# A change to a kernel

A Trainium2 kernel in raw Bass. Each change is traced through the code before it is run; then its result is given, and at the end why.

## The inputs

From the reference program:

~~~python
D_MODEL = 1024
BATCH = 1
SEQ = 512
DEPTH = 2
DEC_BATCH = 1
DEC_SEQ = 32
PAST_LEN = 256
CHUNK = 64
D_MIX = D_MODEL
D_POOL = D_MIX // 4
POOL_WINDOWS = (2, 4, 8, 16)
POOL_GROUP = D_POOL // len(POOL_WINDOWS)
POOL_HIST = max(POOL_WINDOWS) - 1
D_CONF = (D_MIX - D_POOL) // 2
CONF_WIDTH = 31
D_SC = D_MIX - D_POOL - D_CONF
SC_WIDTH = 3
D_IN = D_POOL + 2 * D_CONF + 3 * D_SC
PEER_HEADS = 8
PEER_NKEYS = 128
PEER_EXPERTS = PEER_NKEYS * PEER_NKEYS
PEER_TOPK = 16
PEER_DKEY = 128
PEER_DHALF = PEER_DKEY // 2
PEER_BLOCK = 128
EPS = 1e-6
kernel_name = 'hybrid_pool_conformer_shortconv_peer_step'
_drawn_inputs = setup_inputs
def setup_inputs(seed: int = 0) -> dict:
    key = jax.random.key(seed)
    ks = jax.random.split(key, 24)
    def nrm(k, shape, scale):
        return jax.random.normal(k, shape, jnp.float32) * scale
    return {
        'x_prompt': nrm(ks[0], (BATCH, SEQ, D_MODEL), 1.0),
        'x_sample': nrm(ks[1], (DEC_BATCH, DEC_SEQ, D_MODEL), 1.0),
        'state_pool': nrm(ks[2], (DEPTH, DEC_BATCH, POOL_HIST, D_POOL), 1.0),
        'state_dwconv': nrm(ks[3], (DEPTH, DEC_BATCH, CONF_WIDTH - 1, D_CONF), 0.5),
        'state_shortconv': nrm(ks[4], (DEPTH, DEC_BATCH, SC_WIDTH - 1, D_SC), 1.0),
        'g_mix': 1.0 + nrm(ks[5], (DEPTH, D_MODEL), 0.02),
        'w_in': nrm(ks[6], (DEPTH, D_MODEL, D_IN), D_MODEL ** -0.5),
        'w_pool': nrm(ks[7], (DEPTH, len(POOL_WINDOWS), POOL_GROUP, POOL_GROUP), POOL_GROUP ** -0.5),
        'pool_scale': 1.0 + nrm(ks[8], (DEPTH, D_POOL), 0.02),
        'w_dw': nrm(ks[9], (DEPTH, CONF_WIDTH, D_CONF), CONF_WIDTH ** -0.5),
        'b_dw': nrm(ks[10], (DEPTH, D_CONF), 0.02),
        'ln_g': 1.0 + nrm(ks[11], (DEPTH, D_CONF), 0.02),
        'ln_b': nrm(ks[12], (DEPTH, D_CONF), 0.02),
        'w_sc': nrm(ks[13], (DEPTH, SC_WIDTH, D_SC), SC_WIDTH ** -0.5),
        'w_out': nrm(ks[14], (DEPTH, D_MIX, D_MODEL), D_MIX ** -0.5),
        'g_ffn': 1.0 + nrm(ks[15], (DEPTH, D_MODEL), 0.02),
        'w_q': nrm(ks[16], (DEPTH, D_MODEL, PEER_HEADS * PEER_DKEY), D_MODEL ** -0.5),
        'sub_keys': nrm(ks[17], (DEPTH, PEER_HEADS, 2, PEER_NKEYS, PEER_DHALF), PEER_DHALF ** -0.5),
        'expert_u': nrm(ks[18], (DEPTH, PEER_EXPERTS, D_MODEL), D_MODEL ** -0.5),
        'expert_v': nrm(ks[19], (DEPTH, PEER_EXPERTS, D_MODEL), PEER_HEADS ** -0.5),
        'g_final': 1.0 + nrm(ks[20], (D_MODEL,), 0.02),
    }
def setup_inputs(seed=0):
    import zlib
    import numpy as np
    out = dict(_drawn_inputs(seed))
    spreads = {}
    factors = {'ln_b': 2.804, 'g_final': 2.953}
    for name, (base, spread) in spreads.items():
        noise = np.random.default_rng([zlib.crc32(name.encode()), seed]).standard_normal(out[name].shape)
        drawn = base * np.exp(spread * noise) if base else spread * noise
        out[name] = __import__('jax').numpy.asarray(drawn.astype(out[name].dtype))
    for name, factor in factors.items():
        out[name] = (out[name] * factor).astype(out[name].dtype)
    return out
~~~

## The kernel

This version passes the check below. Parts that the changes do not touch are left out, as marked.

~~~python
import math
from contextlib import ExitStack
import concourse.bass as bass
from concourse import mybir
ALU = mybir.AluOpType
ACT = mybir.ActivationFunctionType
AX = mybir.AxisListType
F32 = mybir.dt.float32
U32 = mybir.dt.uint32
I32 = mybir.dt.int32
P = 128
RING = 13
GROUP = 8
TICKS = 42
# ... lines 15 to 22 left out
QUARTERS = 4
QUARTERED = 2
GELU_AT = ((4, 6, 14, 27), (8, 16, 21, 27))
U_QUARTERS = ([8] * 4 + [16] * 2 + [6, 6, 1, 1, 1, 1, 8, 8] + [2] * 8 + [3, 3, 4, 3, 3],
              [4] * 8 + [2, 2, 2, 2, 8, 8, 4, 4] + [4, 6, 6, 8, 8] + [5, 5, 5, 6, 6, 5])
V_CLOSE = [2, 3, 3, 4, 4, 4] + [4] * 6 + [2] * 3
# ... lines 29 to 34 stand in the diff
V_WEIGHT = [4, 3, 3, 2, 3, 3, 3, 3, 6, 7, 7, 7, 6] + [2] * 11 + [3, 3, 3, 5] + [5] * 11 + [3, 3, 3]
V_ALONE = [2, 2, 2, 2, 3, 3, 3, 3, 7, 8, 7, 7, 5, 2, 3, 2, 3, 2, 4, 2, 2, 2, 2, 2, 6, 6, 2] + [4] * 8 + [2, 0, 4, 4, 2, 2, 2]
V_LATE = [3, 3, 3, 5] + [5] * 10 + [3, 3, 3]
# ... lines 38 to 58 stand in the diff
    SEQ, LS = A["x_prompt"].shape[1], A["x_sample"].shape[1]
    DP, DC, DSC = A["state_pool"].shape[3], A["state_dwconv"].shape[3], A["state_shortconv"].shape[3]
    HP, HC, HS = A["state_pool"].shape[2], A["state_dwconv"].shape[2], A["state_shortconv"].shape[2]
    NE = A["expert_u"].shape[1]
    HEADS, NK, DH = A["sub_keys"].shape[1], A["sub_keys"].shape[3], A["sub_keys"].shape[4]
    TOPK = 16
    KPICK = HEADS * TOPK
    DC8 = D // P
# ... lines 67 to 70 left out
    ITEMS = len(ORDER)
    COPIES = P // LS
    SPICK = KPICK // COPIES
# ... lines 74 to 79 stand in the diff
        return ORDER[m][1] == TILES - 1
    def first_tile(m):
        return ORDER[m][1] == 0
    def width(m):
        return LS if is_sample(m) else P
# ... lines 85 to 89 left out
        return sum(outputs_state(i) for i in range(m + 1))
    def samples(m):
        return sum(is_sample(i) for i in range(m + 1))
# ... lines 93 to 95 left out
        return sum(pairs(i) for i in range(m)) + pair + 1
    def upto(m, part=QUARTERS - 1):
        return QUARTERS + m if m else part + 1
    def weighed(m, part=QUARTERS - 1):
        return QUARTERS * m + part + 1 if m < QUARTERED else (QUARTERS - 1) * QUARTERED + m + 1
    def columns(m, part, quartered):
        return slice(SPICK * part, SPICK * (part + 1)) if m < quartered else slice(0, picks(m))
    def queried(m):
        return m + HEADS // 2
# ... lines 105 to 110 left out
    def share(weight, t0, t1, lo, hi, tick):
        if not t0 <= tick < t1:
            return range(0)
        whole = sum(weight[t0:t1])
        return range(*(lo + math.floor((hi - lo) * sum(weight[t0:t]) / whole + 1e-9) for t in (tick, tick + 1)))
# ... lines 116 to 127 stand in the diff
    def opening():
        first, second = ([key for tick in ticks for key in u_at(0, tick)] for ticks in (range(4), range(4, 6)))
# ... lines 130 to 138 stand in the diff
        engine.wait_ge(s_free[AT[key] % RING], AT[key] // RING + 1)
    def last_u(n):
        return "u", n, picks(n) - 1
    def last_v(v):
        return "v", v, width(v) - 1
# ... lines 144 to 148 left out
    def per_band(v):
        return width(v) // 4
    def bands(v):
# ... lines 152 to 158 stand in the diff
    assert [g for n in range(ITEMS + 1) for tick in range(TICKS) for g in groups_at(n, tick)] == GROUPS
    def ended(n, tick, ago):
        return [n] if QUARTERED <= n < ITEMS and tick == U_END[n] + ago else []
# ... lines 162 to 165 left out
    def sums_at(n, tick):
        return [(i, v) for i, (what, v, _, at) in enumerate(X_PLAN) if at == (n, tick) and what != "norm"]
    def norms_at(n, tick):
# ... lines 169 to 175 stand in the diff
        return moved(X_PLAN.index(next(x for x in X_PLAN if x[0] == "sum" and x[1] == v)) + 1)
    eu = A["expert_u"].rearrange("l e d -> (l e) d")
    ev = A["expert_v"].rearrange("l e d -> (l e) d")
    with ExitStack() as ctx:
        def sb(name, shape, dt=F32):
            return ctx.enter_context(nc.sbuf_tensor(name, shape, dt))
        def ps(name):
            return ctx.enter_context(nc.psum_tensor(name, [P, 1024], F32))
# ... lines 184 to 191 stand in the diff
        x_out = sb("x_out", [P, D])
        hT = sb("hT", [P, DC8, P])
        yT = hT
        xn = hT[:, :, :].rearrange("p c t -> p (c t)")
        work = sb("work", [P, 1440])
# ... lines 197 to 200 left out
        coefT = sb("coefT", [P, 2, P])
        ids = sb("ids", [P, KPICK], U32)
        idsT = sb("idsT", [P, 2, P], U32)
# ... lines 204 to 211 left out
        iota_f = sb("iota_f", [P, TOPK])
# ... lines 213 to 216 left out
        hsum = sb("hsum", [P, HEADS])
        rcnt = sb("rcnt", [P, CP, TOPK])
        eps = sb("eps", [P, 1])
# ... lines 220 to 225 stand in the diff
        FIRST_TAPS = HC + 1 - 8
        PARTS = ((0, 3), (3, 5), (5, 7), (7, 8))
        upper = work[:, 0:1024]
# ... lines 229 to 249 left out
        def laid_off(q):
            turn, o = divmod(LS - 1 + q, LS)
            return strip[:, LS * turn:LS * (turn + HALVES)].rearrange("p (s o) -> p s o", o=LS)[:, :, o]
        laid = laid_off(0)
# ... lines 254 to 259 stand in the diff
        p_conv = tri(psB[:, 0:384])
        p_mean, p_var = psB[:, 0:128], psB[:, 128:256]
        p_ya = tri(psB[:, 512:768])
        q0 = [tri(ps[:, o:o + 256]) for ps in (psB, psH) for o in (0, 512)]
        def scores0(pair, h, half, kept=False):
# ... lines 265 to 309 left out
        s_pC = sem("third_projection_made")
        s_mix = sem("x_projected_out")
        s_qry = sem("queries_made")
        s_sc2 = sem("last_scores_made")
# ... lines 314 to 353 left out
        s_h = sem("h_turned_back")
# ... lines 355 to 363 left out
        s_idsT = sem("turned_ids_ready")
        s_row = [sem(f"row_landed_{j}") for j in range(RING)]
        s_free = [sem(f"row_done_{j}") for j in range(RING)]
# ... lines 367 to 369 left out
        s_cT = sem("turned_coefficients_kept")
        s_strip = sem("coefficients_laid_out")
        s_xo = sem("x_out_loaded")
        s_yend = sem("sums_taken")
# ... lines 374 to 379 stand in the diff
        def rows_of(m):
            k = ORDER[m][1]
            return slice(k * P, k * P + width(m))
# ... lines 383 to 393 left out
        def _(sp):
            def load_params():
                for name, r, n in (("g_mix", 0, DC8), ("g_ffn", DC8, DC8), ("pool_scale", 2 * DC8, CP)):
                    sp.dma_start(rows[r:r + n, 1, 0:DEPTH * P].rearrange("c (l p) -> c l p", l=DEPTH),
                                 A[name].rearrange("l (c p) -> c l p", p=P)).then_inc(s_gn, 16)
                taps = rows[0:NCH, 0, 0:DEPTH * DC].rearrange("r (l c) -> r l c", l=DEPTH)
                for k, e in TAP_LOADS:
                    sp.dma_start(taps[TAP + k:TAP + e, :, :],
                                 A["w_dw"][:, k:e, :].rearrange("l r c -> r l c")).then_inc(s_prm, 16)
                sp.dma_start(taps[STAP:NCH, :, :], A["w_sc"].rearrange("l r c -> r l c")).then_inc(s_prm, 16)
                for name, r in (("b_dw", BIAS), ("ln_g", LNG), ("ln_b", LNB)):
                    sp.dma_start(taps[r:r + 1, :, :],
                                 A[name].rearrange("(a l) c -> a l c", a=1)).then_inc(s_prm, 16)
# ... lines 407 to 411 left out
            def load_w_out(l):
                sp.dma_start(w_out[:, :, :], A["w_out"][l].rearrange("(c p) n -> p c n", p=P)).then_inc(s_wout, 16)
            def load_w_q(l):
                sp.dma_start(w_q[:, :, :], A["w_q"][l].rearrange("(c p) n -> p c n", p=P)).then_inc(s_wq, 16)
# ... lines 416 to 435 left out
            def load_states(m):
                l = layer(m)
                sp.wait_ge(s_idsT, upto(m - 1))
                sp.dma_start(upper[0:HP, 0:DP], A["state_pool"][l, 0]).then_inc(s_hst, 16)
                sp.dma_start(upper[0:HC, DP:DP + DC], A["state_dwconv"][l, 0]).then_inc(s_hst, 16)
                sp.dma_start(upper[0:HS, DP + DC:D], A["state_shortconv"][l, 0]).then_inc(s_hst, 16)
            def store_states(m):
# ... lines 443 to 446 left out
                sp.dma_start(O["new_shortconv_" + o][l, 0], upper[0:HS, DP + DC:D]).then_inc(s_nso, 16)
            def mixer(m, tick):
# ... lines 449 to 452 left out
                if tick == X1:
                    sp.wait_ge(s_x1, m + 1)
                    sp.dma_start(x_mid[rows_of(m), :], xb[0:width(m), :]).then_inc(s_xst, 16)
                if tick == LOAD_X and m + 1 < ITEMS:
                    load_x(m + 1)
                if tick == LOAD_X and m == 0:
                    sp.wait_ge(s_k1, 1)
                    sp.dma_start(keys_1, x_out[:, :]).then_inc(s_k1st, 16)
            def banded(v, dram):
# ... lines 462 to 467 stand in the diff
                    else:
                        sp.wait_ge(s_k1st, 16)
                        sp.wait_ge(s_ids, routed(0, QUARTERS - 1))
                    sp.wait_ge(s_xst, 16 * (v + 1))
                    for chip, dram in banded(v, x_mid[rows_of(v), :]):
# ... lines 473 to 479 stand in the diff
                    sp.wait_ge(s_fin, NORMS.index(v) + 1)
                    k = ORDER[v][1]
# ... lines 482 to 484 left out
                if n == SWITCH:
                    before = sum(layer(m) == 0 for m in range(ITEMS))
                    if tick == SWITCH_W_IN:
                        sp.wait_ge(s_pC, before)
# ... lines 489 to 491 left out
                    if tick == SWITCH_W_OUT:
                        sp.wait_ge(s_mix, before)
                        load_w_out(1)
                    if tick == SWITCH_W_Q:
                        sp.wait_ge(s_qry, queried(before - 1))
                        load_w_q(1)
                        sp.wait_ge(s_sc2, before)
                        sp.wait_ge(s_k1st, 16)
                        sp.dma_start(keys[:, :, :].rearrange("p h n -> p (h n)"), keys_1).then_inc(s_k1ld, 16)
                if (n, tick) == (ITEMS - 1, 1):
                    sp.wait_ge(s_xst, 16 * ITEMS)
                    sp.wait_ge(s_xn2, ITEMS)
                    sp.wait_ge(s_qtT, turned(ITEMS - 1, 1))
# ... lines 505 to 520 left out
            sp.wait_ge(s_nso, 48 * state_count(ITEMS - 1))
            sp.wait_ge(s_xst, 16 * ITEMS)
        @block.gpsimd
        def _(pool):
            halved = [0]
            def add_halves(part, left):
                while left > 1:
                    half = (left + 1) // 2
                    nc.gpsimd.tensor_tensor(part[:, 0:left - half], part[:, 0:left - half], part[:, half:left],
                                            ALU.add).then_inc(s_pp, 1)
# ... lines 531 to 533 left out
            def first_conv():
# ... lines 535 to 538 left out
                nc.gpsimd.tensor_tensor(zc[:, CC - 1, :], prod[:, 0, :], prod[:, 16, :], ALU.add).then_inc(s_c2, 1)
                pool.wait_ge(s_p2, 3)
                add_halves(prod01, HC + 1 - FIRST_TAPS)
                pool.sem_inc(s_c1, 1)
            nc.gpsimd.memset(w_pool[:, :, :], 0.0).then_inc(s_wpz, 1)
            nc.gpsimd.memset(ident[:, :], 0.0).then_inc(s_const, 1)
            nc.gpsimd.iota(iota_i[:, :], pattern=[[1, TOPK]], base=0, channel_multiplier=0).then_inc(s_const, 1)
            pool.wait_ge(s_const, 2)
            nc.gpsimd.affine_select(out=ident[:, :], in_=ident[:, :], compare_op=ALU.not_equal, fill=1.0,
                                    base=0, pattern=[[-1, P]], channel_multiplier=1).then_inc(s_const, 1)
# ... lines 549 to 554 stand in the diff
                    table, index = eu, ids[:, i:i + 1]
                else:
                    if m == 0 and i % LS == 0:
                        pool.wait_ge(s_idsT, upto(0, i // LS))
                    elif i == 0:
                        pool.wait_ge(s_idsT, upto(m))
                    t = index_column(m, i)
                    table, index = ev, idsT[:, m % 2, t:t + 1]
                if at == RING - 1:
                    pool.wait_ge(s_sc2, 1)
                if at >= RING:
                    pool.wait_ge(s_free[j], at // RING)
                nc.gpsimd.indirect_dma_start(out=rows[:, j, :], out_offset=None, in_=table[:, :],
                                             in_offset=bass.IndirectOffsetOnAxis(ap=index, axis=0))\
                    .then_inc(s_row[j], 16)
        @block.scalar
        def _(act):
            steps = [0]
            def step(ins):
                ins.then_inc(act_step, 1)
                steps[0] += 1
            def settle():
                act.wait_ge(act_step, steps[0])
            def rms_std(src, junk, out, n, done):
                step(nc.scalar.activation(junk, src, ACT.Square, accum_out=stat[0:n, out:out + 1]))
                settle()
                nc.scalar.activation(stat[0:n, out + 1:out + 2], stat[0:n, out:out + 1], ACT.Sqrt,
                                     bias=eps[0:n, :], scale=1.0 / D).then_inc(done, 1)
            def norm_rows(m, col, inverted, done):
                act.wait_ge(inverted, m + 1)
                if m and col == 0:
                    act.wait_ge(s_h, m)
                nc.scalar.activation(xn, xb[:, :], ACT.Copy, scale=stat[:, col + 1:col + 2]).then_inc(done, 1)
# ... lines 588 to 593 left out
            def mixer(m, tick):
# ... lines 595 to 647 left out
                if tick == NORM2 and m == 0:
                    act.wait_ge(s_t2, 1)
                    act.sem_inc(s_xn2, 1)
                elif tick == NORM2:
                    norm_rows(m, 2, s_inv2, s_xn2)
                if tick == SCORES:
                    act.wait_ge(s_qry, queried(m))
# ... lines 655 to 657 left out
                    for q in range(2):
                        cols = slice(512 * q, 512 * q + 512)
                        nc.scalar.copy(xb[:, cols], psB[:, cols]).then_inc(s_qt, 1)
# ... lines 661 to 666 left out
            def exponents(m, part):
                act.wait_ge(s_e, upto(m, part))
# ... lines 669 to 674 left out
            def gelu_of(n, part=0):
# ... lines 676 to 678 left out
                    nc.scalar.activation(dots[:, cols], dots[:, cols], ACT.Gelu).then_inc(s_gelu, 1)
                else:
# ... lines 681 to 686 stand in the diff
                nc.scalar.copy(coefT[:, n, LS * part:LS * (part + 1)], coef_turned[n][part]).then_inc(s_cT, 1)
            def keep_scores():
                act.wait_ge(s_sc2, 1)
                act.wait_ge(s_k1st, 16)
                nc.scalar.copy(x_out[:, :], psB[:, :]).then_inc(s_sck, 1)
            def lay_out_quarter(v, g):
                part, g4 = divmod(g, LS // GROUP)
                k = GROUPS.index((v, g))
                act.wait_ge(s_cT, weighed(v, part))
# ... lines 696 to 704 left out
                act.sem_inc(s_strip, 1)
            def lay_out(v, g):
                k = GROUPS.index((v, g))
                act.wait_ge(s_cT, weighed(v))
# ... lines 709 to 711 left out
                if v == QUARTERED and g < 2:
                    for q in range(1, COPIES):
                        step(nc.scalar.copy(laid_off(q)[:, k % 2 * GROUP:(k % 2 + 1) * GROUP], strip[:, 0:GROUP]))
                    settle()
                dst, src = laid[:, k % 2 * GROUP:(k % 2 + 1) * GROUP], coefT[:, v % 2, 0:width(v)]
# ... lines 717 to 726 stand in the diff
            def root_table():
                nc.scalar.activation(junk[:, :], eps[:, :], ACT.Sqrt)
            def first_products():
# ... lines 730 to 733 left out
                for k in range(1, HC + 1):
                    if k == 16:
                        settle()
                        act.sem_inc(s_p2, 1)
# ... lines 738 to 740 left out
                act.sem_inc(s_p2, 1)
# ... lines 742 to 746 left out
                act.sem_inc(s_p2, 1)
            def first_queries():
                for pair in range(HEADS // 2):
                    act.wait_ge(s_qry, pair + 1)
# ... lines 751 to 771 left out
            for n in range(ITEMS + 2):
                for tick in range(TICKS):
# ... lines 774 to 784 left out
                        keep_coefficients(v)
                    for i, v in norms_at(n, tick):
# ... lines 787 to 792 stand in the diff
                        else:
                            lay_out(v, g)
        @block.tensor
        def _(pe):
# ... lines 797 to 811 left out
            def turn_quarter_ids(part):
                pe.wait_ge(s_idf, upto(0, part))
                turn_quarter(ids_turned[part], idf[0], part).then_inc(s_iT, 1)
            def turn_quarter_coefficients(n, part):
                pe.wait_ge(s_coef, weighed(n, part))
                if (n, part) == (0, 1):
                    pe.wait_ge(s_idsT, upto(0, 2))
# ... lines 819 to 857 left out
            def mixer(m, tick):
# ... lines 859 to 1014 left out
                if tick == FINISH:
                    pe.wait_ge(s_idf, upto(m))
# ... lines 1017 to 1022 left out
            def turn_h(n):
                if n:
                    pe.wait_ge(s_cT, weighed(n - 1))
# ... lines 1026 to 1028 left out
                last.then_inc(s_h, 1)
            def turn_coefficients(n):
                pe.wait_ge(s_coef, weighed(n))
                turn_tile(n, psH, coef).then_inc(s_cturn, 1)
            def add_tokens(some):
                for _, v, i in some:
# ... lines 1035 to 1041 stand in the diff
                        pe.wait_ge(s_strip, k + 1)
                    landed(pe, ("v", v, i))
                    a, b = place(v, i)
                    first = (k % 2 * GROUP + i % GROUP + 1) * LS - 1 - (QUARTERS * b if v < QUARTERED else b)
                    start, stop = i < 4, i + 4 >= width(v)
                    for half in (0, 512):
                        last = nc.tensor.matmul(acc[LS * a:LS * (a + 1), half:half + 512], strip[:, first:first + LS],
# ... lines 1049 to 1054 stand in the diff
                    pe.wait_ge(s_win[part], 16)
                    for k in range(*PARTS[part]):
                        for c in range(CP, DC8):
                            last = nc.tensor.matmul(psB[:, c * P:(c + 1) * P], w_in[:, k, c * P:(c + 1) * P], hT[:, k, :],
                                                    start=k == 0 and c in (CP, 4), stop=k == DC8 - 1,
                                                    skip_group_check=True)
# ... lines 1061 to 1080 left out
            def first_queries():
                pe.wait_ge(s_hT2a, 1)
                pe.wait_ge(s_wq, 16)
                def queries(pair):
                    for k in range(DC8):
                        if k == 4 and pair == 0:
                            pe.wait_ge(s_hT2, 1)
                        for h in (2 * pair, 2 * pair + 1):
                            last = nc.tensor.matmul(q0[pair][:, h % 2, :], w_q[:, k, h * P:(h + 1) * P], hT[:, k, :],
                                                    start=k == 0 and h % 2 == 0, stop=k == DC8 - 1,
                                                    skip_group_check=True)
# ... lines 1092 to 1137 left out
            for n in range(ITEMS + 1):
                for tick in range(TICKS):
# ... lines 1140 to 1148 left out
                            turn_quarter_coefficients(n, part)
                    for v in ended(n, tick, TURN):
# ... lines 1151 to 1156 stand in the diff
                        for _ in mixer(n + 1, tick):
                            if tokens:
                                add_tokens(tokens[:some])
# ... lines 1160 to 1165 left out
        def _(dve):
            steps = [0]
            def step(ins):
                ins.then_inc(dve_step, 1)
                steps[0] += 1
            def settle(back=0):
                if steps[0] > back:
                    dve.wait_ge(dve_step, steps[0] - back)
            def chain(ins):
                step(ins)
                settle()
            def consts():
# ... lines 1178 to 1181 left out
                dve.sem_inc(s_ones, 1)
# ... lines 1183 to 1309 left out
            def top_keys(m, pair):
                q = pair // 2
                src = psA if q else psB
                some = [(h, half) for h in range(2) for half in range(2)]
# ... lines 1314 to 1332 left out
            def experts(m, pair):
# ... lines 1334 to 1357 left out
                if m == 0 or pair == pairs(m) - 1:
                    dve.sem_inc(s_idf, 1)
                chain(nc.vector.tensor_scalar(ids[:, o:o + SPICK], idf[m][:, o:o + SPICK],
                                              float(layer(m) * NE), None, ALU.add))
                dve.sem_inc(s_ids, 1)
            def logits(m, part=0):
                cols = columns(m, part, 1)
                heads = (cols.stop - cols.start) // TOPK
                b3 = best[:, cols].rearrange("p (h k) -> p h k", k=TOPK)
                chain(nc.vector.tensor_copy(hsum[:, 0:heads], b3[:, :, 0]))
                chain(nc.vector.tensor_tensor(b3, b3, hsum[:, 0:heads].unsqueeze(2).to_broadcast([P, heads, TOPK]),
# ... lines 1369 to 1375 stand in the diff
                                              None, ALU.add))
                dve.sem_inc(s_idsT, 1)
            def turned_quarter(part):
                dve.wait_ge(s_iT, upto(0, part))
                chain(nc.vector.tensor_scalar(idsT[:, 0, LS * part:LS * (part + 1)], ids_turned[part],
                                              float(layer(0) * NE), None, ALU.add))
                dve.sem_inc(s_idsT, 1)
            def softmax(m, part=0):
# ... lines 1384 to 1387 left out
                dve.wait_ge(s_exp, upto(m, part))
                if m:
                    dve.wait_ge(s_cturn, weighed(m - 1))
# ... lines 1391 to 1425 left out
            def mixer(m, tick):
# ... lines 1427 to 1498 left out
                elif tick == X1:
                    dve.wait_ge(s_mix, m + 1)
                    nc.vector.tensor_tensor(xb[:, :], psA[:, :], xb[:, :], ALU.add).then_inc(s_x1, 1)
# ... lines 1502 to 1504 left out
                if tick == HT2_SET and m == 0:
                    dve.wait_ge(s_t2a, 1)
                    scale_turned(psB, l, DC8, 0, 4).then_inc(s_hT2a, 1)
                    dve.wait_ge(s_t2, 1)
                    scale_turned(psB, l, DC8, 4, DC8).then_inc(s_hT2, 1)
                    dve.wait_ge(s_std2, 1)
                    invert_std(FIRST_STD).then_inc(s_inv2, 1)
                elif tick == HT2_SET:
                    dve.wait_ge(s_t2, m + 1)
                    scale_turned(psB, l, DC8).then_inc(s_hT2, 1)
# ... lines 1515 to 1524 left out
            def weigh(n, part=0):
                cols = columns(n, part, QUARTERED)
                dve.wait_ge(s_gelu, weighed(n, part))
                nc.vector.tensor_tensor(coef[:, cols], dots[:, cols], gates[:, cols], ALU.mult)\
                    .then_inc(s_coef, 1)
            def take_row(n, r):
                j = AT["u", n, r] % RING
                if r == 0:
                    dve.wait_ge(s_h, n + 1)
                landed(dve, ("u", n, r))
                nc.vector.tensor_tensor_reduce(rows[:, j, :], rows[:, j, :], psH[:, :], 1.0, 0.0,
# ... lines 1536 to 1544 stand in the diff
                dve.wait_ge(s_fstd, NORMS.index(v) + 1)
                chain(invert_std(col, n))
                nc.vector.scalar_tensor_tensor(out=x_out[0:n, :], in0=x_out[0:n, :], scalar=stat[0:n, col + 1:col + 2],
                                               in1=xb[0:n, :], op0=ALU.mult, op1=ALU.mult).then_inc(s_fin, 1)
# ... lines 1549 to 1570 left out
            for n in range(ITEMS + 2):
                for tick in range(TICKS):
# ... lines 1573 to 1578 left out
                    picked = u_at(n, tick)
# ... lines 1580 to 1585 left out
                    if n == 0:
                        for _ in first_routing(tick):
                            if picked:
                                take_row(n, picked.pop(0)[2])
                    if n + 1 < ITEMS:
# ... lines 1591 to 1596 stand in the diff
        'pool_scale', 'w_dw', 'b_dw', 'ln_g', 'ln_b', 'w_sc', 'w_out', 'g_ffn', 'w_q', 'sub_keys', 'expert_u',
        'expert_v', 'g_final']
_OUTS = ['y_prompt', 'y_sample', 'new_pool_prompt', 'new_dwconv_prompt', 'new_shortconv_prompt',
         'new_pool_sample', 'new_dwconv_sample', 'new_shortconv_sample']
def kernel(**inputs):
# ... lines 1602 to 1607 left out
    for name in _INS:
        a = _np.ascontiguousarray(inputs[name])
        arrays[f"in_{name}"] = a
        ins[name] = nc.dram_tensor(f"in_{name}", a.shape, _mybir.dt.from_np(a.dtype), kind="ExternalInput").ap()
# ... lines 1612 to 1614 left out
    for _ in range(2):
# ... lines 1616 to 1622 left out
~~~

## The check

Each version is built for the chip and then run in the instruction-level simulator with its race detector on. The run must end, and the outputs must be finite and agree with the reference within bounds. A version can fail by a data race, a semaphore race, a deadlock, NaN or inf, wrong values, a read of memory that it has not written, or a refusal by the build. The simulator fills memory that was never written with NaN and refuses most reads of bytes that still belong to an earlier tile.

## Change 1, to the kernel above

~~~diff
--- before.py
+++ after.py
@@ -29,6 +29,10 @@
 V_QUARTERS = ([0] * 5 + [32, 0, 2, 5, 5, 5, 5, 1, 1, 0, 2, 2, 1, 1, 1, 1, 2, 2, 2, 3, 3, 2] + V_CLOSE,
               [0] * 9 + [6, 6, 6, 2, 2, 2, 2, 0, 2, 1, 2, 1, 2, 2, 2, 3, 3, 2] + V_CLOSE)
 PARKED = 3
+DENSE = (6, 8)
+QUAD = 4
+SPILL_AT, RELOAD_AT = (6, 29), (8, 12)
+S_PLAN = {9: (33, 42, 0, 28), 10: (0, 31, 28, 128)}
 ORDER = [(0, 0), (0, 1), (0, 2), (0, 3), (0, 4), (1, 0), (1, 1), (1, 4), (1, 2), (1, 3)]
 U_WEIGHT = [0, 5, 5, 6, 7, 7, 7, 7] + [0] * 34
 U_LONG = [0, 6, 6, 7, 7, 8, 7, 8, 0, 0, 0, 0, 1, 6, 6] + [5] * 9 + [7, 7] + [0] * 16
@@ -38,21 +42,23 @@
 V_CONV = [1] * 8 + [6] * 4 + [0] * 13 + V_LATE
 V_SHORT = [0.5] * 8 + [6] * 4 + [0] * 13 + V_LATE
 V_LIGHT = [1] * 8 + [4] * 4 + [0.5] * 13 + V_LATE
-V_OWN = {0: V_QUARTERS[0], 1: V_QUARTERS[1], 2: V_CONV, 3: V_LIGHT, 4: V_ALONE, 5: V_SHORT, 6: V_LIGHT, 7: V_ALONE, 8: V_SHORT}
-U_END = [27, 27, 26, 26, 8, 26, 26, 8, 26, 26]
+V_OWN = {0: V_QUARTERS[0], 1: V_QUARTERS[1], 2: V_CONV, 3: V_LIGHT, 4: V_ALONE, 5: V_SHORT, 6: V_LIGHT, 7: V_ALONE, 8: V_SHORT, 9: [1] * 42,
+         10: [2] * 31 + [5] * 11}
+U_END = [27, 27, 26, 26, 8, 26, 26, 8, 26, 32]
+U_OWN = {9: [4] * 32}
+HOT_AT = {9: [2] * 32}
 GELU, WEIGH, TURN = 0, 1, 2
 V_PLAN = {0: [(0, 42, 0, 0, 128)], 1: [(0, 42, 1, 0, 96)],
           2: [(0, 25, 1, 96, 128), (29, 42, 2, 0, 56)],
           3: [(0, 25, 2, 56, 84), (25, 35, 2, 84, 128)], 4: [(0, 36, 3, 0, 128), (37, 42, 4, 0, 14)],
-          5: [(1, 14, 4, 14, 32), (29, 42, 5, 0, 56)],
-          6: [(0, 25, 5, 56, 84), (25, 35, 5, 84, 128)], 7: [(0, 36, 6, 0, 128), (37, 42, 7, 0, 14)],
-          8: [(1, 14, 7, 14, 32), (29, 42, 8, 0, 56)], 9: [(0, 25, 8, 56, 128), (29, 42, 9, 0, 48)],
-          10: [(0, 42, 9, 48, 128)]}
+          5: [(1, 14, 4, 14, 32), (29, 42, 5, 0, 40)],
+          6: [(0, 42, 5, 40, 88)], 7: [(0, 36, 5, 88, 128)],
+          8: [(0, 42, 7, 0, 12)], 9: [(0, 31, 7, 12, 32), (37, 42, 9, 0, 10)],
+          10: [(0, 42, 9, 10, 128)]}
 X_PLAN = [("sum", 0, (0, 36), (1, 2)), ("sum", 1, (2, 10), (2, 27)), ("sum", 2, (3, 10), (3, 36)),
-          ("sum", 3, (4, 10), (4, 36)), ("sum", 4, (5, 8), (5, 15)), ("sum", 5, (6, 10), (6, 36)),
-          ("sum", 6, (7, 10), (7, 36)), ("sum", 7, (8, 8), (8, 15)), ("norm", 5, (9, 2), (9, 4)),
-          ("norm", 6, (9, 8), (9, 10)), ("norm", 7, (9, 14), (9, 16)), ("both", 8, (9, 18), (9, 27)),
-          ("both", 9, (10, 20), (11, 0))]
+          ("sum", 3, (4, 10), (4, 36)), ("sum", 4, (5, 8), (5, 15)), ("sum", 5, (7, 10), (7, 36)),
+          ("sum", 7, (8, 10), (9, 32)), ("norm", 5, (9, 33), (9, 36)), ("norm", 7, (9, 39), (10, 0)),
+          ("both", 6, (10, 20), (11, 0)), ("both", 8, (11, 1), (11, 2)), ("both", 9, (11, 3), (11, 4))]
 SWITCH, SWITCH_W_IN, SWITCH_W_OUT, SWITCH_W_Q = 3, 9, 19, 27
 def build(nc, A, O):
     DEPTH, D = A["g_mix"].shape
@@ -74,6 +80,7 @@
     HALVES = 2 * GROUP
     assert (CP, CC, CS, DC8, KPICK, NK, DH, COPIES, SPICK) == (2, 3, 3, 8, 128, 128, 64, 4, 32)
     assert sorted(ORDER) == [(l, k) for l in range(DEPTH) for k in range(TILES)]
+    GATHERED = [v for v in range(ITEMS) if v not in DENSE]
     def layer(m):
         return ORDER[m][0]
     def is_sample(m):
@@ -116,12 +123,22 @@
     def picks(n):
         return SPICK if is_sample(n) else KPICK
     def u_at(n, tick):
+        if n in U_OWN:
+            return [("u", n, r) for r in share(U_OWN[n], 0, U_END[n], 0, picks(n), tick)]
         if 0 <= n < QUARTERED:
             return [("u", n, r) for r in range(sum(U_QUARTERS[n][:tick]), sum(U_QUARTERS[n][:tick + 1]))]
         return [("u", n, r) for r in share(U_LONG if U_END[n] > 8 else U_WEIGHT, 0, U_END[n], 0, picks(n), tick)] if 0 <= n < ITEMS else []
     def v_at(n, tick):
         weight = V_OWN.get(n, V_WEIGHT)
         return [("v", v, i) for t0, t1, v, lo, hi in V_PLAN.get(n, ()) for i in share(weight, t0, t1, lo, hi, tick)]
+    def s_at(n, tick):
+        if n not in S_PLAN:
+            return []
+        t0, t1, lo, hi = S_PLAN[n]
+        return [("s", DENSE, b) for b in share([1] * TICKS, t0, t1, lo, hi, tick)]
+    def hot_at(n, tick):
+        counts = HOT_AT.get(n, [])
+        return range(sum(counts[:tick]), sum(counts[:tick + 1]))
     def merged(some, others):
         both = [((i + 0.5) / len(part), p, key) for p, part in enumerate((some, others)) for i, key in enumerate(part)]
         return [key for _, _, key in sorted(both)]
@@ -130,9 +147,9 @@
         some = [key for tick in range(6) for key in v_at(0, tick)]
         return first[:-PARKED - 1] + merged(first[-PARKED - 1:], some[:PARKED]) + merged(second, some[PARKED:])
     FETCHES = opening() + [key for n in range(ITEMS + 1) for tick in range(0 if n else 6, TICKS)
-                           for key in v_at(n, tick) + u_at(n, tick)]
+                           for key in merged(s_at(n, tick), v_at(n, tick)) + u_at(n, tick)]
     AT = {key: i for i, key in enumerate(FETCHES)}
-    assert len(AT) == sum(picks(v) + width(v) for v in range(ITEMS))
+    assert len(AT) == sum(picks(v) for v in range(ITEMS)) + sum(width(v) for v in GATHERED) + NK
     def landed(engine, key):
         engine.wait_ge(s_row[AT[key] % RING], 16 * (AT[key] // RING + 1))
     def done(engine, key):
@@ -152,7 +169,7 @@
         return 4 if is_sample(v) else 1
     def spread(v):
         return P if is_sample(v) else width(v)
-    GROUPS = [(v, g) for v in range(ITEMS) for g in range(width(v) // GROUP)]
+    GROUPS = [(v, g) for v in GATHERED for g in range(width(v) // GROUP)]
     def groups_at(n, tick):
         after = v_at(n, tick + 1) if tick + 1 < TICKS else v_at(n + 1, 0)
         return [(v, i // GROUP) for _, v, i in after if i % GROUP == 0]
@@ -169,7 +186,9 @@
         return [(i, v) for i, (what, v, _, at) in enumerate(X_PLAN) if at == (n, tick) and what != "sum"]
     SUMS = [v for what, v, _, _ in X_PLAN if what != "norm"]
     NORMS = [v for what, v, _, _ in X_PLAN if what != "sum"]
-    assert SUMS == list(range(ITEMS))
+    assert sorted(SUMS) == list(range(ITEMS)) and [v for v in SUMS if v in GATHERED] == GATHERED
+    def summed(v):
+        return SUMS.index(v) + 1
     def moved(entries):
         return 16 * sum(bands(X_PLAN[i][1]) for i in range(entries))
     def stored(v):
@@ -184,8 +203,8 @@
         def sem(name):
             return ctx.enter_context(nc.semaphore(name))
         w_in = sb("w_in_sb", [P, DC8, D_IN])
-        w_out = sb("w_out_sb", [P, DC8, D])
-        w_q = sb("w_q_sb", [P, DC8, D])
+        w_oq = sb("w_out_q_sb", [P, 2, DC8, D])
+        w_out, w_q = w_oq[:, 0, :, :], w_oq[:, 1, :, :]
         keys = sb("keys", [P, HEADS, NK])
         rows = sb("rows", [P, RING, D])
         xb = sb("x_mix", [P, D])
@@ -220,6 +239,18 @@
         junk = sb("junk", [P, 1])
         x_mid = nc.dram_tensor("x_mid", [SEQ + LS, D], F32).ap()
         keys_1 = nc.dram_tensor("keys_1", [P, HEADS * NK], F32).ap()
+        kept_coef = nc.dram_tensor("kept_coef", [P, P], F32).ap()
+        kept_ids = nc.dram_tensor("kept_ids", [P, P], U32).ap()
+        w_in_all = w_in[:, :, :].rearrange("p c n -> p (c n)")
+        spread_w = [w_in_all[:, 0:NK * P].rearrange("p (j t) -> p j t", t=P),
+                    w_oq[:, :, :, :].rearrange("p q c n -> p (q c n)").rearrange("p (j t) -> p j t", t=P)]
+        aside = w_in_all[:, NK * P:NK * P + 8 * P].rearrange("p (k t) -> p k t", t=P)
+        sides = [aside[:, 0:2, :], aside[:, 2:4, :]]
+        side_bits = aside[:, 4:6, :].bitcast(U32)
+        coef_back, ids_back = aside[:, 6, :], aside[:, 7, :].bitcast(U32)
+        hot = [buf.rearrange("p c t -> p (c t)").rearrange("p (s q n) -> p s q n", s=2, q=QUAD)
+               for buf in (hT[:, :, :], keys[:, :, :])]
+        count_row = work[:, 1040:1040 + NK]
         NCH = HC + 1 + 3 + HS + 1
         TAP, BIAS, LNG, LNB, STAP = 0, HC + 1, HC + 2, HC + 3, HC + 4
         TAP_LOADS = ((0, 16), (16, 24), (24, 28), (28, HC + 1))
@@ -254,6 +285,8 @@
         psA, psB, psH, acc = ps("psA"), ps("psB"), ps("psH"), ps("acc")
         def tri(ap):
             return ap.rearrange("p (c t) -> p c t", t=P)
+        spread_ps = [tri(ps[:, o:o + 512]) for ps in (psB, psA) for o in (0, 512)]
+        dense_acc = dict(zip(DENSE, (psA, psB)))
         p_u, p_val, p_gate = tri(psB[:, 0:256]), tri(psB[:, 256:640]), tri(psB[:, 640:1024])
         p_sh, p_sb = tri(psA[:, 0:384]), tri(psA[:, 384:768])
         p_sc01, p_sc2 = tri(psA[:, 768:1024]), tri(psB[:, 896:1024])
@@ -374,6 +407,12 @@
         s_fstd = sem("final_std")
         s_fin = sem("final_normed")
         s_xost = sem("x_out_stored")
+        s_spill = sem("first_dense_tile_kept")
+        s_back = sem("first_dense_tile_back")
+        s_hot = sem("one_hots_made")
+        s_spread = sem("weights_spread")
+        s_wide = sem("spread_weights_copied")
+        s_dense = sem("dense_sums_made")
         dve_step = sem("dve_step")
         act_step = sem("act_step")
         block = ctx.enter_context(nc.Block())
@@ -462,6 +501,17 @@
                 size = width(v) // bands(v)
                 return [(x_out[q * LS:q * LS + size, :], dram[q * size:(q + 1) * size, :]) for q in range(bands(v))]
             def edges(n, tick):
+                if (n, tick) == SPILL_AT:
+                    a = DENSE[0]
+                    sp.wait_ge(s_idsT, upto(a))
+                    sp.wait_ge(s_cT, weighed(a))
+                    sp.dma_start(kept_coef, coefT[:, a % 2, :]).then_inc(s_spill, 16)
+                    sp.dma_start(kept_ids, idsT[:, a % 2, :]).then_inc(s_spill, 16)
+                if (n, tick) == RELOAD_AT:
+                    sp.wait_ge(s_pC, ITEMS)
+                    sp.wait_ge(s_spill, 32)
+                    sp.dma_start(coef_back, kept_coef).then_inc(s_back, 16)
+                    sp.dma_start(ids_back, kept_ids).then_inc(s_back, 16)
                 for i, v in loads_at(n, tick):
                     if i:
                         sp.wait_ge(s_xost, moved(i))
@@ -473,7 +523,7 @@
                         sp.dma_start(chip, dram).then_inc(s_xo, 16)
                 for i, v in sums_at(n, tick):
                     if X_PLAN[i][0] == "sum":
-                        sp.wait_ge(s_yend, v + 1)
+                        sp.wait_ge(s_yend, summed(v))
                         for chip, dram in banded(v, x_mid[rows_of(v), :]):
                             sp.dma_start(dram, chip).then_inc(s_xost, 16)
                 for i, v in norms_at(n, tick):
@@ -549,6 +599,12 @@
             first_conv()
             for at, (kind, m, i) in enumerate(FETCHES):
                 j = at % RING
+                if kind == "s":
+                    pool.wait_ge(s_free[j], at // RING)
+                    nc.gpsimd.dma_start(out=rows[:, j, :],
+                                        in_=A["expert_v"][layer(m[0])].rearrange("(i n) d -> i n d", n=NK)[:, i, :])\
+                        .then_inc(s_row[j], 16)
+                    continue
                 if kind == "u":
                     if i % SPICK == 0:
                         pool.wait_ge(s_ids, routed(m, i // SPICK))
@@ -681,6 +737,8 @@
                     nc.scalar.activation(dots[:, cols], dots[:, cols], ACT.Gelu, scale=first_scale).then_inc(s_gelu, 1)
             def keep_coefficients(n):
                 act.wait_ge(s_cturn, weighed(n))
+                if n == DENSE[0] + 2:
+                    act.wait_ge(s_spill, 32)
                 nc.scalar.copy(coefT[:, n % 2, 0:width(n)], psH[:, 0:width(n)]).then_inc(s_cT, 1)
             def keep_quarter(n, part):
                 act.wait_ge(s_cturn, weighed(n, part))
@@ -717,10 +775,20 @@
                 dst = dst.rearrange("p (b a) -> p b a", a=4)
                 src = src.rearrange("p (a b) -> p b a", a=4)[:, g * GROUP // 4:(g + 1) * GROUP // 4, :]
                 nc.scalar.copy(dst, src).then_inc(s_strip, 1)
+            def keep_spread(k):
+                x, q = divmod(k, P // QUAD)
+                if k == 0:
+                    act.wait_ge(s_pC, ITEMS)
+                if q == 0 and x:
+                    act.wait_ge(s_mix, ITEMS)
+                    act.wait_ge(s_qry, queried(ITEMS - 1))
+                act.wait_ge(s_spread, k + 1)
+                nc.scalar.copy(spread_w[x][:, :, QUAD * q:QUAD * (q + 1)].rearrange("p j t -> p t j"), spread_ps[k % 4])\
+                    .then_inc(s_wide, 1)
             def final_std(i, v):
                 n = spread(v)
                 if X_PLAN[i][0] == "both":
-                    act.wait_ge(s_yend, v + 1)
+                    act.wait_ge(s_yend, summed(v))
                 else:
                     act.wait_ge(s_xo, moved(i + 1))
                 rms_std(x_out[0:n, :], work[0:n, 0:D], final_column(v), n, s_fstd)
@@ -787,6 +855,8 @@
                         final_std(i, v)
                     if n + 1 < ITEMS:
                         mixer(n + 1, tick)
+                    for k in hot_at(n, tick):
+                        keep_spread(k)
                     for v, g in groups_at(n, tick):
                         if v < QUARTERED:
                             lay_out_quarter(v, g)
@@ -1035,7 +1105,7 @@
                     at = AT["v", v, i]
                     k = GROUPS.index((v, i // GROUP))
                     if i == 0 and v:
-                        pe.wait_ge(s_yend, v)
+                        pe.wait_ge(s_yend, summed(GATHERED[GATHERED.index(v) - 1]))
                     if i == 0 and v == 0:
                         pe.wait_ge(s_idsT, upto(0, 1))
                     if i % GROUP == 0:
@@ -1049,6 +1119,31 @@
                                                 rows[:, at % RING, half:half + 512], start=start, stop=stop,
                                                 skip_group_check=True)
                     last.then_inc(s_free[at % RING], 1)
+            def spread_weights(k):
+                if k == 0:
+                    pe.wait_ge(s_idsT, upto(ITEMS - 1))
+                if k >= 4:
+                    pe.wait_ge(s_wide, k - 3)
+                pe.wait_ge(s_hot, k + 1)
+                for q in range(QUAD):
+                    last = nc.tensor.matmul(spread_ps[k % 4][:, q, :], hot[k % 2][:, 0, q, :], hot[k % 2][:, 1, q, :],
+                                            start=True, stop=True)
+                last.then_inc(s_spread, 1)
+            def add_experts(some):
+                for key in some:
+                    _, _, b = key
+                    at = AT[key]
+                    if b == 0:
+                        pe.wait_ge(s_wide, len(DENSE) * P // QUAD)
+                    landed(pe, key)
+                    for x, v in enumerate(DENSE):
+                        for half in (0, 512):
+                            last = nc.tensor.matmul(dense_acc[v][:, half:half + 512], spread_w[x][:, b, :],
+                                                    rows[:, at % RING, half:half + 512],
+                                                    start=b == 0, stop=b == NK - 1, skip_group_check=True)
+                        if b == NK - 1:
+                            last.then_inc(s_dense, 1)
+                    pe.sem_inc(s_free[at % RING], 1) if b == NK - 1 else last.then_inc(s_free[at % RING], 1)
             def first_projection():
                 pe.wait_ge(s_hT, 1)
                 def gated(part):
@@ -1151,6 +1246,9 @@
                         turn_coefficients(v)
                     if tick == TURN_H and n + 1 < ITEMS:
                         turn_h(n + 1)
+                    for k in hot_at(n, tick):
+                        spread_weights(k)
+                    add_experts(s_at(n, tick))
                     tokens = v_at(n, tick)
                     some = 8 if (n, tick) == (0, 5) else 4
                     if n + 1 < ITEMS:
@@ -1369,7 +1467,9 @@
                                               ALU.subtract))
                 dve.sem_inc(s_e, 1)
             def turned_ids(m):
-                if m >= 2:
+                if m - 2 == DENSE[0]:
+                    dve.wait_ge(s_spill, 32)
+                elif m >= 2:
                     done(dve, last_v(m - 2))
                 dve.wait_ge(s_iT, upto(m))
                 chain(nc.vector.tensor_scalar(idsT[:, m % 2, 0:width(m)], psA[:, 0:width(m)], float(layer(m) * NE),
@@ -1536,9 +1636,47 @@
                                                ALU.mult, ALU.add, dots[:, r:r + 1]).then_inc(s_free[j], 1)
             def take_sums(i, v):
                 n = spread(v)
-                done(dve, last_v(v))
+                if v in DENSE:
+                    dve.wait_ge(s_dense, DENSE.index(v) + 1)
+                else:
+                    done(dve, last_v(v))
                 dve.wait_ge(s_xo, moved(i + 1))
-                nc.vector.tensor_tensor(x_out[0:n, :], acc[0:n, :], x_out[0:n, :], ALU.add).then_inc(s_yend, 1)
+                nc.vector.tensor_tensor(x_out[0:n, :], (dense_acc[v] if v in DENSE else acc)[0:n, :], x_out[0:n, :], ALU.add).then_inc(s_yend, 1)
+            def hot_sides(x):
+                ids_t = ids_back if x == 0 else idsT[:, DENSE[1] % 2, :]
+                if x == 0:
+                    dve.wait_ge(s_back, 32)
+                    dve.wait_ge(s_h, ITEMS)
+                    dve.wait_ge(s_sc2, ITEMS)
+                    chain(nc.vector.scalar_tensor_tensor(
+                        out=count_row.rearrange("p (a b) -> p a b", b=TOPK),
+                        in0=iota_f[:, 0:NK // TOPK].unsqueeze(2).to_broadcast([P, NK // TOPK, TOPK]),
+                        scalar=float(TOPK), in1=iota_f[:, 0:TOPK].unsqueeze(1).to_broadcast([P, NK // TOPK, TOPK]),
+                        op0=ALU.mult, op1=ALU.add))
+                step(nc.vector.tensor_scalar(side_bits[:, 0, :], ids_t, 7, NK - 1,
+                                             ALU.logical_shift_right, ALU.bitwise_and))
+                step(nc.vector.tensor_scalar(side_bits[:, 1, :], ids_t, NK - 1, None, ALU.bitwise_and))
+                settle()
+                chain(nc.vector.tensor_copy(sides[x], side_bits))
+            def one_hots(k):
+                x, q = divmod(k, P // QUAD)
+                if q == 0:
+                    hot_sides(x)
+                    if x:
+                        dve.wait_ge(s_cT, weighed(DENSE[1]))
+                if k >= 2:
+                    dve.wait_ge(s_spread, k - 1)
+                coef_t = coef_back if x == 0 else coefT[:, DENSE[1] % 2, :]
+                t = QUAD * q
+                step(nc.vector.tensor_tensor(hot[k % 2][:, 0, :, :],
+                                             count_row.unsqueeze(1).to_broadcast([P, QUAD, NK]),
+                                             sides[x][:, 0, t:t + QUAD].unsqueeze(2).to_broadcast([P, QUAD, NK]),
+                                             ALU.is_equal))
+                for i in range(QUAD):
+                    step(nc.vector.tensor_scalar(hot[k % 2][:, 1, i, :], count_row, sides[x][:, 1, t + i:t + i + 1],
+                                                 coef_t[:, t + i:t + i + 1], ALU.is_equal, ALU.mult))
+                settle()
+                dve.sem_inc(s_hot, 1)
             def final_norm(v):
                 n, col = spread(v), final_column(v)
                 dve.wait_ge(s_gfin, 16)
@@ -1591,6 +1729,11 @@
                         for _ in mixer(n + 1, tick):
                             if picked:
                                 take_row(n, picked.pop(0)[2])
+                    for k in hot_at(n, tick):
+                        one_hots(k)
+                        for _ in range(2):
+                            if picked:
+                                take_row(n, picked.pop(0)[2])
                     for _, _, r in picked:
                         take_row(n, r)
 _INS = ['x_prompt', 'x_sample', 'state_pool', 'state_dwconv', 'state_shortconv', 'g_mix', 'w_in', 'w_pool',
~~~

### Trace

1. The diff, in order.
 - Constants: `DENSE = (6, 8)`, `S_PLAN`, `HOT_AT`, and new `V_PLAN`, `X_PLAN`, `U_END`, `U_OWN`. Items 6 and 8 lose their gathered "v" rows, and items 5, 7 and 9 get later ones.
 - `GATHERED`, `u_at`, `s_at`, `FETCHES` and `AT`: items and keys for the 13-slot ring; `hot_at`: the numbers k of the one-hot and spread steps.
 - `GROUPS`, `SUMS`, `summed`: strip groups and `s_yend` counts.
 - Buffers: `w_oq` merges `w_out` and `w_q`. `spread_w`, `aside`, `hot` and `count_row` alias `w_in`, `w_oq`, `hT`, `keys` and `work`.
 - PSUM: `spread_ps` and `dense_acc` over psA and psB.
 - Semaphores: `s_spill`, `s_back`, `s_hot`, `s_spread`, `s_wide`, `s_dense`.
 - SP: spill at (6,29) and reload at (8,12). Pool: plain "s" row loads.
 - ACT: `keep_spread` and a spill wait in `keep_coefficients`.
 - PE: `spread_weights`, `add_experts`. DVE: `turned_ids`, `take_sums`, `hot_sides`, `one_hots`.

2. Sizes. D_IN = 256 + 768 + 1152 = 2176, so `w_in_all` has 8 × 2176 = 17408 columns. `spread_w[0]` takes 16384 and `aside` takes 8 × 128 = 1024, total 17408, an exact fit. `w_oq` is 2 × 8 × 1024 = 16384, exactly `spread_w[1]`. `hot` views have 2 × 4 × 128 = 1024 columns, equal to `hT` and `keys`. `count_row` ends at 1168 of 1440. The views are in bounds.

3. Does the spill protect item 6's data? Items 6 and 8 share slot 0 of `coefT` and `idsT`. The stores wait `s_idsT` at `upto(6)` and `s_cT` at `weighed(6)`. The overwrites wait `s_spill` at 32 in both `turned_ids(8)` and `keep_coefficients(8)`. Two DMAs of 16 must both land in full to reach 32, so these lines close it. The reload waits 32 as well, and `hot_sides(0)` waits `s_back` at 32.

4. PSUM for the spread. Each `spread_ps` entry is 512 fp32 columns, one 2 KiB bank. For k = 4 PE waits `s_wide` at 1, the copy of k = 0. For k = 63 it waits 60, the copy of k = 59. The four `start=True` matmuls use separate columns and do not accumulate across one another, so clearing the bank's bits loses nothing. `add_experts` waits `s_wide` at 2 × 128 / 4 = 64, and `HOT_AT` gives 32 × 2 = 64. That ordering holds.

5. The 128 "s" keys: ticks 33 to 41 of n = 9 take 28, and ticks 0 to 30 of n = 10 take 100. On b = 127 the final matmul increments `s_dense`; slot release then uses `pe.sem_inc`, which is not attached to that matmul. No later fetch may need that slot's release, and the order of the remaining "v" rows around it would decide. It is secondary to the next finding.

6. The moved "v" rows change the `idsT` reuse wait. `turned_ids` now reads `if m - 2 == DENSE[0]: dve.wait_ge(s_spill, 32)` and `elif m >= 2: done(dve, last_v(m - 2))`. For m = 9, m - 2 = 7, so the second branch waits for `("v", 7, 31)`: `ORDER[7]` is (1, 4), the sample tile, of width 32. When does that row run? `V_PLAN[8]` is `(0, 42, 7, 0, 12)`, and `V_PLAN[9]` holds `(0, 31, 7, 12, 32)`. With weight `[1] * 42`, tick 0 gives floor(20/31) = 0 rows, a middle tick gives zero or one, and tick 30 runs from 12 + floor(600/31) = 31 to 32. So row 31 is added by PE at (9,30). Before the change it was added by n = 8, tick 13.

7. Does PE need `turned_ids(9)` earlier than (9,30)? At (9,0) `hot_at` gives k = 0 and 1, and `spread_weights(0)` executes `pe.wait_ge(s_idsT, upto(ITEMS - 1))`. `upto(9)` is 4 + 9 = 13. The printed increments of `s_idsT` are four from `turned_quarter` and one from each `turned_ids(m)`. Items 1 to 9 give nine, so 13 needs every one of them, item 9 included.

8. Can `turned_ids(9)` finish first? It waits `s_free[AT % 13]` at `AT // 13 + 1` for key ("v", 7, 31). A slot's count rises once per fetched row in that slot, and Pool refills a slot only after the previous row's release. The needed value therefore comes only from that row's own matmul, `last.then_inc(s_free[at % RING], 1)` in `add_tokens`. PE's stream has `spread_weights(k)` at (9,0) ahead of `add_tokens` at (9,30). The Trainium skill's page on TensorE says MATMULs stay in program order, and only LDWEIGHTS is pulled ahead. A queue blocked on 13 cannot reach the later row.
 - PE at (9,0) waits for DVE's `turned_ids(9)`.
 - DVE's `turned_ids(9)` waits for PE at (9,30).
 The caller of `turned_ids` is left out, but its place in DVE's stream does not matter: wherever it stands, the cycle holds.

9. Does some other line shorten this? `s_spill` covers only m = 8, and `GATHERED` still contains 7, so `last_v(7)` is a real key in `AT`. Nothing raises `s_idsT` otherwise. The cycle stands.

10. Item 7 shows the same pattern. `turned_ids(7)` waits `last_v(5)`, row 127 of item 5, now at (7,35) by `(0, 36, 5, 88, 128)`; formerly n = 6. If the left-out caller runs it in n = 6 with the item's routing, DVE stops before taking item 7's "u" rows. Those 32 rows are interleaved with the "v" rows in a ring of 13, so Pool and PE would stop too. The position of the call is not printed, so this earlier stop is probable only.

11. Weighing. Space and the spill ordering hold up. The sure fault is the cycle between `spread_weights(0)` at (9,0) and `turned_ids(9)`, independent of timing, with a likely earlier stop at item 7. No final sum of item 9 can be reached. The forecast is a deadlock.

Verdict before the run: it deadlocks (chance of passing: 4 in 100).

### Result

The version deadlocked.

~~~text
DeadlockException: Deadlock detected!
simulate(): machine quiescent with 9 timeline(s) still parked — deadlock:
  Core 0: ACT waits for DVE, DVE waits for PE, PE waits for ACT.
  Core 0: ACT is stuck at I-9196 (Activation, kernel.py:635): turned_ids_ready (Sem187) is 10 and must be >= 11. DVE I-21219 (EventSemaphore, just before kernel.py:1491) would add 1, but comes 2 instructions after I-21216, where DVE is stuck; 2 more instructions would add to it.
  Core 0: DVE is stuck at I-21216 (EventSemaphore, just before kernel.py:1475): row_done_8 (Sem209) is 110 and must be >= 116. PE I-13332 (Matmult, kernel.py:1118) would add 1, but comes 27 instructions after I-13296, where PE is stuck; 46 more instructions would add to it.
  Core 0: PE is stuck at I-13296 (EventSemaphore, just before kernel.py:1118): coefficients_laid_out (Sem218) is 79 and must be >= 80. ACT I-9201 (TensorCopy, kernel.py:777) would add 1, but comes 4 instructions after I-9196, where ACT is stuck; 24 more instructions would add to it.
  Core 0: PL is stuck at I-6118 (RegisterMove, just before kernel.py:623): row_done_2 (Sem203) is 110 and must be >= 111. PE I-13298 (Matmult, kernel.py:1118) would add 1, but comes 2 instructions after I-13296, where PE is stuck; 47 more instructions would add to it.
  Core 0: SP is stuck at 
~~~

## Trying a fix

Step 10 found this stop: ACT's 11 is upto(7), DVE's 116 likely belongs to item 5's row 127, PE's 80 to its row 88. Steps 6 to 8 give item 9 likewise. Both need rows finishing earlier; step 5's unattached release needs a completion wait.

~~~diff
--- before.py
+++ after.py
@@ -52,7 +52,7 @@
           2: [(0, 25, 1, 96, 128), (29, 42, 2, 0, 56)],
           3: [(0, 25, 2, 56, 84), (25, 35, 2, 84, 128)], 4: [(0, 36, 3, 0, 128), (37, 42, 4, 0, 14)],
-          5: [(1, 14, 4, 14, 32), (29, 42, 5, 0, 40)],
-          6: [(0, 42, 5, 40, 88)], 7: [(0, 36, 5, 88, 128)],
-          8: [(0, 42, 7, 0, 12)], 9: [(0, 31, 7, 12, 32), (37, 42, 9, 0, 10)],
+          5: [(1, 14, 4, 14, 32), (29, 42, 5, 0, 56)],
+          6: [(0, 25, 5, 56, 84), (25, 35, 5, 84, 128)], 7: [(37, 42, 7, 0, 14)],
+          8: [(1, 14, 7, 14, 32)], 9: [(37, 42, 9, 0, 10)],
           10: [(0, 42, 9, 10, 128)]}
 X_PLAN = [("sum", 0, (0, 36), (1, 2)), ("sum", 1, (2, 10), (2, 27)), ("sum", 2, (3, 10), (3, 36)),
@@ -1144,5 +1144,9 @@
                         if b == NK - 1:
                             last.then_inc(s_dense, 1)
-                    pe.sem_inc(s_free[at % RING], 1) if b == NK - 1 else last.then_inc(s_free[at % RING], 1)
+                    if b == NK - 1:
+                        pe.wait_ge(s_dense, len(DENSE))
+                        pe.sem_inc(s_free[at % RING], 1)
+                    else:
+                        last.then_inc(s_free[at % RING], 1)
             def first_projection():
                 pe.wait_ge(s_hT, 1)
~~~

Items 5 and 7 again end at (6,34) and (8,13), where the passing kernel released their slots; that also keeps keep_coefficients(7) from overwriting item 5's coefficients. Row counts still total 128 and 32, and item 7 starts after the sum of item 5 at (7,36). No space is added. The run above stopped before the dense path in items 9 and 10, so a second fault there is the main risk. Chance of passing: 66 in 100.

The patched version passed the check.

The pass confirms that the earlier `V_PLAN` rows cure the cycle; it was not run on a chip. The patch gives up the wider spread of items 5 and 7, and no run tested `pe.wait_ge(s_dense, len(DENSE))` alone. "Both need rows finishing earlier" is too strong: a third slot might also do, but none was tried. "(8,13)" should be (8,11), since `V_SHORT` is 0 at ticks 12 and 13, and "items 9 and 10" means n = 9 and 10. DVE's 116 does belong to row 127: `AT` is 1432 for item 5's row 88, and 39 "v" rows and 32 "u" rows later it is 1503 = 115 × 13 + 8 for row 127, which gives slot 8 and a count of 116.

## Why change 1 failed

The deciding rule is in the code: each engine meets its waits in stream order, so an increment that comes behind a blocked wait on the same engine cannot free it. ACT's wait for `turned_ids(7)`, on a line left out and known from its message, stands before the lay-out of row 88's group. PE must pass row 88 to reach row 127, and DVE's `turned_ids(7)` waits for row 127. A chip would hang too, since the Trainium skill's debugging-hangs page names unsatisfiable semaphore waits as a cause. Before the change, item 5's last row stood at (6,34) and item 7's at (8,11), ahead of the waits that need the reused slot.

The trace in hindsight. The forecast was right, but the fault called sure was not the one met: the run stopped in item 7. Step 10 had the right wait and rows, ranked only probable and resting on a left-out caller; step 11 put item 9 first.

Step 10 stops Pool and PE through the ring of "u" rows, a possible route but not the one met: PE stopped on `s_strip`, and Pool on the release of row 88, which PE's I-13298 would give.

The item 9 cycle stands in the code, not run; the patched version ends item 7 at (8,11). Step 5's `pe.sem_inc` doubt was never run alone: 56 rows of item 9 are fetched after that row into 13 slots, so a later fetch does need that release, and the patched version puts a wait on `s_dense` before it.

The trace also passed over `coefT`: `keep_coefficients(7)` writes item 5's slot, likely at (7,10), while groups of item 5 were still to be laid out.

To carry over. When a schedule moves the last use of a double-buffered slot to a later item, find the wait that reuses the slot two items on, and check that the moved last use does not depend, directly or through another engine, on passing a wait for that reuse.
